# A change to a kernel

A Trainium2 kernel in Tile for eight cores. Each change is traced through the code before it is run; then its result is given, and at the end why.

## The inputs

From the reference program:

~~~python
D_MODEL = 1024
BATCH = 1
SEQ = 512
DEPTH = 2
GRID_W = 64
CTX_LEN = 256
HEAD_DIM = 64
NA_HEADS = 8
NA_WIDTH = NA_HEADS * HEAD_DIM
WIN_R = 8
WIN_C = 16
GQA_Q_HEADS = 8
GQA_KV_HEADS = 2
GQA_GROUP = GQA_Q_HEADS // GQA_KV_HEADS
GQA_WIDTH = GQA_Q_HEADS * HEAD_DIM
GQA_KV_WIDTH = GQA_KV_HEADS * HEAD_DIM
Q_BLOCK = 128
ROPE_THETA = 10000.0
ROT_AXIS = HEAD_DIM // 2
EPS = 1e-6
SPLIT_SIZES = (NA_WIDTH, NA_WIDTH, GQA_KV_WIDTH, GQA_KV_WIDTH,
               NA_WIDTH, GQA_WIDTH, NA_WIDTH, GQA_WIDTH, D_MODEL, D_MODEL)
KV_COLS = 2 * NA_WIDTH + 2 * GQA_KV_WIDTH
IN_COLS = sum(SPLIT_SIZES)
kernel_name = "hybrid_na_gqa_prefix_dit"
_drawn_inputs = setup_float32
def setup_float32(seed: int = 0) -> dict:
    key = jax.random.key(0)
    ks = jax.random.split(key, 16)
    f32 = jnp.float32
    nrm = lambda k, shape, s: jax.random.normal(k, shape, f32) * s
    return {
        "x": nrm(ks[0], (BATCH, SEQ, D_MODEL), 1.0),
        "c": nrm(ks[1], (BATCH, D_MODEL), 1.0),
        "ctx": nrm(ks[2], (BATCH, CTX_LEN, D_MODEL), 1.0),
        "c_ctx": nrm(ks[3], (D_MODEL,), 1.0),
        "w_ada": nrm(ks[4], (DEPTH, D_MODEL, 3 * D_MODEL), D_MODEL ** -0.5),
        "b_ada": nrm(ks[5], (DEPTH, 3 * D_MODEL), 0.02),
        "norm_g": 1.0 + nrm(ks[6], (DEPTH, D_MODEL), 0.05),
        "w_in": nrm(ks[7], (DEPTH, D_MODEL, IN_COLS), D_MODEL ** -0.5),
        "q_norm_a": 1.0 + nrm(ks[8], (DEPTH, HEAD_DIM), 0.05),
        "k_norm_a": 1.0 + nrm(ks[9], (DEPTH, HEAD_DIM), 0.05),
        "q_norm_b": 1.0 + nrm(ks[10], (DEPTH, HEAD_DIM), 0.05),
        "k_norm_b": 1.0 + nrm(ks[11], (DEPTH, HEAD_DIM), 0.05),
        "rpb": nrm(ks[12], (DEPTH, NA_HEADS, 2 * WIN_R - 1, 2 * WIN_C - 1), 0.1),
        "w_o_a": nrm(ks[13], (DEPTH, NA_WIDTH, D_MODEL), NA_WIDTH ** -0.5),
        "w_o_b": nrm(ks[14], (DEPTH, GQA_WIDTH, D_MODEL), GQA_WIDTH ** -0.5),
        "w_out": nrm(ks[15], (DEPTH, D_MODEL, D_MODEL), D_MODEL ** -0.5),
    }
def setup_float32(seed=0):
    import zlib
    import numpy as np
    out = dict(_drawn_inputs(seed))
    spreads = {}
    factors = {'b_ada': 3.645,
     'norm_g': 3.98,
     'q_norm_a': 8.0,
     'k_norm_a': 8.0,
     'q_norm_b': 8.0,
     'k_norm_b': 8.0,
     'rpb': 8.0}
    for name, (base, spread) in spreads.items():
        noise = np.random.default_rng([zlib.crc32(name.encode()), seed]).standard_normal(out[name].shape)
        drawn = base * np.exp(spread * noise) if base else spread * noise
        out[name] = __import__('jax').numpy.asarray(drawn.astype(out[name].dtype))
    for name, factor in factors.items():
        out[name] = (out[name] * factor).astype(out[name].dtype)
    return out
def setup_inputs():
    return {k: jnp.asarray(v).astype(jnp.bfloat16) for k, v in setup_float32(0).items()}
~~~

## The kernel

This version passes the check below.

~~~python
import numpy as np
import ml_dtypes
import concourse.tile as tile
import concourse.bass as bass
from concourse.libnrt import PhysicalAddress
from concourse.replica_groups import get_dma_mask_from_physical, logical_to_physical_core_id
from concourse import mybir
AF = mybir.ActivationFunctionType
OP = mybir.AluOpType
AX = mybir.AxisListType
BF, F32, F32R, F16 = mybir.dt.bfloat16, mybir.dt.float32, mybir.dt.float32r, mybir.dt.float16
ALL = ("core_a", "core_b", "hbm")
G = [list(range(8))]
SL = [(0, 3), (1, 5), (3, 7), (5, 8)]
XL = [(0, 4), (0, 6), (2, 8), (4, 8)]
XO = [0, 4, 10, 16]
NEG = -1e30
LO, HI, FULL = slice(0, 64), slice(64, 128), slice(0, 128)
def input_shard_spec():
    return {
        "ctx": (None, ALL, None),
        "w_ada": (None, None, ALL),
        "b_ada": (None, ALL),
        "rpb": (None, ALL, None, None),
    }
def _tables():
    cst = np.zeros((128, 512), np.float32)
    cst[:, 0:128] = np.eye(128)
    cst[:, 128:256] = 1.0 / 1024
    cst[0:64, 256:320] = 1.0 / 64
    cst[64:128, 320:384] = 1.0 / 64
    cst[0:64, 384:448] = np.eye(64)
    for h in range(2):
        for a in range(2):
            for j in range(16):
                cst[64 + a * 32 + h * 16 + j, 384 + 64 + h * 32 + a * 16 + j] = 1.0
    cst = cst.astype(ml_dtypes.bfloat16)
    inv = 1.0 / (10000.0 ** (np.arange(16, dtype=np.float32) / 16))
    rope = np.ones((64, 2, 72), np.float32)
    for a, sl in enumerate((slice(0, 8), slice(8, 72))):
        ang = np.arange(sl.stop - sl.start, dtype=np.float32)[None] * inv[:, None].astype(np.float32)
        for h in range(2):
            s = slice(h * 32 + a * 16, h * 32 + a * 16 + 16)
            rope[s, 0, sl] = np.cos(ang)
            rope[s, 1, sl] = np.sin(ang) if h == 0 else -np.sin(ang)
    p = np.arange(128)
    kc0 = (p // 64) * 8 + p % 8
    mask = np.full((128, 20, 8), NEG, np.float32)
    for kt in range(4):
        for s in range(*XL[kt]):
            qc = s * 8 + np.arange(8)
            cs = np.clip(qc - 8, 0, 48)
            kc = 16 * kt + kc0
            ok = (kc[:, None] >= cs[None]) & (kc[:, None] < cs[None] + 16)
            mask[:, XO[kt] + s - XL[kt][0], :] = np.where(ok, 0.0, NEG)
    late = np.zeros((128, 704), ml_dtypes.bfloat16)
    late[:, 0:256] = cst[:, 256:512]
    late[:, 256:416] = mask.reshape(128, 160).astype(ml_dtypes.bfloat16)
    late[64:128, 416:704] = rope.reshape(64, 144).view(ml_dtypes.bfloat16)
    return np.ascontiguousarray(cst[:, 0:256]), late.view(np.float32)
def kernel(tc, ins, outs):
    nc = tc.nc
    v, sc, gp, pe = nc.vector, nc.scalar, nc.gpsimd, nc.tensor
    out = outs[0]
    x, c, ctx, c_ctx = ins["x"], ins["c"], ins["ctx"], ins["c_ctx"]
    w_ada, b_ada, norm_g, w_in = ins["w_ada"], ins["b_ada"], ins["norm_g"], ins["w_in"]
    pid = nc.partition_id()
    cst_np, late_np = _tables()
    cst_d = nc.inline_tensor(cst_np, name="cst_d")
    late_d = nc.inline_tensor(late_np, name="late_d")
    zero_d = nc.inline_tensor(np.zeros((3, 47), ml_dtypes.bfloat16), name="zero_d")
    rscr = nc.dram_tensor("rscr", (1, 3 * 512), BF, kind="Internal")
    escr = nc.dram_tensor("escr", (2, 16, 15, 32), BF, kind="Internal")
    with tc.sbuf_pool(name="sb", bufs=1) as sb, tc.psum_pool(name="ps", bufs=1) as psp, \
            tc.manual_schedule():
        sc.preload_act_table_set("natural_log_exp_and_others")
        PS = psp.tile([128, 4096], F32, name="PS")
        def B(i):
            return PS[:, 512 * i:512 * i + 512]
        def T(shape, dt, name):
            return sb.tile(shape, dt, name=name)
        cv2 = T([128, 2, 8], BF, "cv2")
        wada = T([128, 2, 8, 384], BF, "wada")
        wsrc = w_ada.rearrange("l (p k) c -> l p k c", p=128)
        cst = T([128, 256], BF, "cst")
        latef = T([128, 352], F32, "late")
        late = latef[:].bitcast(BF)
        rows = T([32, 128], BF, "rows")
        rows2 = T([4, 128], BF, "rows2")
        xn_ = T([128, 1024], BF, "xn")
        xn = xn_[0:64]
        cn_ = T([128, 1024], BF, "cn")
        cn = cn_[0:32]
        nc.sync.dma_start(out=cv2[:, 0, :], in_=c[0, :].rearrange("(p k) -> p k", p=128))
        nc.scalar.dma_start(out=cv2[:, 1, :], in_=c_ctx[:].rearrange("(p k) -> p k", p=128))
        nc.sync.dma_start(out=wada[:, 0, 0:4], in_=wsrc[0, :, 0:4])
        nc.sync.dma_start(out=wada[:, 0, 4:8], in_=wsrc[0, :, 4:8])
        warm_ = T([128, 512], F16, "pt0")
        v.memset(rows[:], 0.0)
        v.memset(warm_[:], 0.0)
        gp.dma_start(out=rows[16:22, :], in_=b_ada[:, :].flatten().rearrange("(r p) -> r p", p=128))
        gp.dma_start(out=rows[0:16, :], in_=norm_g[:, :].flatten().rearrange("(r p) -> r p", p=128))
        gp.dma_start(out=bass.AP(rscr, 0, [[512, 3], [1, 47]]), in_=zero_d[:, :])
        gp.dma_start(out=bass.AP(rscr, 47, [[512, 2], [1, 465]]), in_=ins["rpb"][:, 0].rearrange("l a b -> l (a b)"))
        for r0, nm in ((0, "q_norm_"), (2, "k_norm_")):
            for i in range(2):
                gp.dma_start(out=rows2[r0:r0 + 2, 64 * i:64 * i + 64], in_=ins[nm + "ab"[i]][:, :])
        nc.scalar.dma_start(out=cst[:], in_=cst_d[:, :])
        nc.sync.dma_start(out=xn, in_=x[0].rearrange("(r c) d -> r c d", c=64)[:, bass.ds(pid * 8, 8), :])
        WC = {n: T([128, 8, w], BF, "WC" + n) for n, w in (("k", 128), ("q", 128), ("v", 128), ("z", 128), ("g", 256))}
        WF = {n: T([128, 8, w], F32R, "WF" + n) for n, w in (("k", 128), ("q", 128), ("v", 128), ("z", 128), ("g", 256))}
        WO = T([128, 8, 1024], BF, "WO")
        WOUT = T([128, 8, 1024], BF, "WOUT")
        COLS = {"k": [(0, 1, 64), (1024, 4, 64)], "q": [(1280, 1, 64), (1792, 1, 64)],
                "v": [(512, 1, 64), (1152, 4, 64)], "z": [(2304, 1, 64), (2816, 1, 64)],
                "g": [(3328, 1, 128), (4352, 1, 128)]}
        def load_win(l, names, part=(0, 1)):
            for nm in names:
                for i, (base, div, n) in enumerate(COLS[nm]):
                    if i not in part:
                        continue
                    off = (pid // div if div > 1 else pid) * n + base
                    nc.sync.dma_start(out=WC[nm][:, :, i * n:i * n + n],
                                      in_=w_in[l, :, bass.ds(off, n)].rearrange("(k p) c -> p k c", p=128))
        def conv(nm, e):
            if nm in "kq":
                e.tensor_copy(WF[nm][:, :, 0:64], WC[nm][:, :, 0:64])
                for h in range(2):
                    e.tensor_copy(WF[nm][:, :, 64 + 32 * h:96 + 32 * h].rearrange("p k (a j) -> p k a j", a=2),
                                  WC[nm][:, :, 64:128].rearrange("p k (a h j) -> p k h a j", a=2, h=2)[:, :, h])
            else:
                e.tensor_copy(WF[nm][:], WC[nm][:])
        def load_wo(l):
            for i in range(2):
                hs = slice(4 * i, 4 * i + 4)
                nc.sync.dma_start(out=WO[0:64, hs], in_=ins["w_o_a"][l].rearrange("(h p) c -> p h c", p=64)[:, hs])
                nc.sync.dma_start(out=WO[64:128, hs], in_=ins["w_o_b"][l].rearrange("(h p) c -> p h c", p=64)[:, hs])
        def load_wout(l):
            for i in range(4):
                hs = slice(2 * i, 2 * i + 2)
                nc.sync.dma_start(out=WOUT[:, hs], in_=ins["w_out"][l].rearrange("(k p) c -> p k c", p=128)[:, hs])
        nc.sync.dma_start(out=cn, in_=ctx[0])
        load_win(0, "kq")
        mask = late[:, 256:416].rearrange("p (s c) -> p s c", c=8)
        TB = [T([128, 8, 32], BF, f"TB{l}") for l in range(2)]
        def load_escr(l):
            nc.sync.dma_start(out=escr[l], in_=bass.AP(rscr, 39 + 512 * l, [[1, 16], [31, 15], [1, 32]]))
        def load_tb(l):
            for g2 in range(2):
                nc.sync.dma_start(out=TB[l][g2 * 64:g2 * 64 + 64].rearrange("p a b -> p (a b)"),
                                  in_=bass.AP(escr, (l * 16 + g2 * 8) * 480, [[32, 8], [480, 8], [1, 256]]))
        cf = T([128, 128], F32R, "cf")
        eps = T([128, 1], F32, "eps")
        vec = T([128, 32], F32, "vec")
        qkv = T([128, 4], F32, "qkv")
        rope = latef[:, 208:352].rearrange("p (f n) -> p f n", f=2)
        rg = T([128, 2, 2, 8], F32, "rg")
        XT = T([128, 8, 96], F32, "XT")
        XG = T([128, 8, 96], F32, "XG")
        c35 = T([128, 1], F32, "c35")
        QA, KA, QB, KB = (T([128, 768], F32R, n) for n in ("QA", "KA", "QB", "KB"))
        VA = T([128, 6, 128], F16, "VA")
        VB = T([128, 6, 128], F16, "VB")
        BIAS = T([128, 20, 8, 8], BF, "BIAS")
        MOD = [T([128, 8, 6], F32, f"MOD{l}") for l in range(2)]
        HF = [T([128, 8 * n, 8], F32R, f"HF{n}") for n in (64, 32)]
        AT = [T([128, 8, 96], F16, f"AT{l}") for l in range(2)]
        TG = [T([128, 8, 2, 96], F16, f"TG{l}") for l in range(2)]
        OUT_ = T([128, 8, 512], BF, "OUT")
        XR = xn_[:].bitcast(F32).rearrange("p (s f) -> p s f", s=8)
        xres = cn_[:].bitcast(F32)
        wfree = wada[:].rearrange("p a b c -> p (a b c)").bitcast(F32)
        gR = wfree[:, 0:512]
        gcol = wada[:].rearrange("p a b c -> p (a b c)")[:, 1024:2048].rearrange("p (i b m) -> p i b m", i=2, b=8)
        hv = [HF[q][:].rearrange("p (R t) b -> p R t b", R=8) for q in range(2)]
        ident, on1024, bd64 = cst[:, 0:128], cst[:, 128:256], cf[:]
        zt = T([128, 768], F32, "zt")
        rt = T([128, 2, 2, 512], F32, "rt")
        sq = T([128, 8, 96], BF, "sq")
        rs = T([128, 96], F32, "rs")
        ht = zt[:].rearrange("p (b t) -> p b t", b=8)
        hf = [T([128, n, 8], F32R, f"hf{n}") for n in (64, 32)]
        sqk = [T([128, 512], F32R, f"sqk{i}") for i in range(2)]
        rq = [T([128, 512], F32, f"rq{i}") for i in range(2)]
        pt = [warm_] + [T([128, 512], F16, f"pt{i}") for i in range(1, 6)]
        mm_ = T([128, 4], F32, "mm_")
        ma, mb, mc = (T([128, 4], BF, n) for n in ("ma", "mb", "mc"))
        mbc = T([128, 4], BF, "mbc")
        vt = T([128, 768], F16, "vt")
        sz = T([128, 768], F32, "sz")
        lnd = T([128, 768], F32, "lnd")
        t2 = [lnd[:, 0:512], zt[:, 0:512]]
        att = T([128, 768], F16, "att")
        tg = [T([128, 8, 2, n], F16, f"tg{n}") for n in (64, 32)]
        sg = [T([128, 512], F32, f"sg{i}") for i in range(2)]
        t1 = [t[:] for t in sg]
        m1 = [T([128, 4, 96], F16, f"m1{i}") for i in range(2)]
        m2 = [T([128, 4, 96], F16, f"m2{i}") for i in range(2)]
        mg = T([128, 8, 96], F16, "mg")
        xf = T([128, 8, 64], BF, "xf")
        xo = sq[:].rearrange("p b t -> p (b t)")[:, 0:512]
        v.memset(sz[:], 0.0)
        v.memset(lnd[:], 1.0)
        for e, t, q in ((v, QA, HI), (v, QB, LO), (gp, KA, HI), (gp, KB, LO)):
            e.tensor_copy(t[q, :], sz[q, :])
        gp.memset(BIAS[:], NEG)
        cs_ = T([128, 2, 8], F32, "cs_")
        ce = T([128, 2, 8], F32, "ce")
        chl = T([128, 4, 8], F16, "chl")
        v.memset(eps[:], 1e-6)
        v.memset(c35[:], 35.0)
        v.tensor_scalar(cs_[:], cv2[:], -1.0, 80.0, op0=OP.mult, op1=OP.min)
        sc.activation(ce[:], cs_[:], AF.Exp)
        sc.activation(KA[64:65, :], lnd[64:65, :], AF.Copy)
        sc.activation(KB[0:1, :], lnd[0:1, :], AF.Copy)
        v.tensor_scalar(ce[:], ce[:], 1.0, None, op0=OP.add)
        v.reciprocal(ce[:], ce[:])
        v.tensor_tensor(out=cs_[:], in0=cv2[:], in1=ce[:], op=OP.mult)
        v.tensor_copy(chl[:, 0:2], cs_[:])
        v.tensor_tensor(out=chl[:, 2:4], in0=cs_[:], in1=chl[:, 0:2], op=OP.subtract)
        def warm(n, lhsT, rhs, b=3):
            w = B(b)
            for i in range(n):
                pe.matmul(w[:, 0:rhs.free_size()], lhsT=lhsT, rhs=rhs, start=True, stop=True)
        v.memset(VA[:], 1.0)
        v.memset(VB[:], 1.0)
        warm(11, warm_[:, 0:128], warm_[:])
        shared = [t[:] for t in MOD + HF + AT + TG + [OUT_]] + [XR]
        with tc.collective(replica_groups=G, shared_outs=shared, sems=20) as cc:
            sems = iter(cc.sems)
            def bcast(dst, src, **kw):
                s = next(sems)
                inc = cc.remote_dma_broadcast_einops(dst, src, remote_sem=s, **kw)
                cc.wait_inc(s, inc, acquire=[dst])
            mods = {}
            def mod_part(l):
                mp = B(0 if l else 1)[:, 0:12].rearrange("p (b q) -> p b q", b=3)
                for b in range(3):
                    for k in range(8):
                        pe.matmul(mp[:, b], lhsT=wada[:, l, k, b * 128:b * 128 + 128], rhs=chl[:, :, k],
                                  start=(k == 0), stop=(k == 7))
                mm = T([128, 3, 4], F32, f"mm{l}")
                my = T([128, 3, 2], F32, f"my{l}")
                v.tensor_copy(mm[:], mp)
                v.tensor_tensor(out=my[:], in0=mm[:, :, 0:2], in1=mm[:, :, 2:4], op=OP.add)
                v.tensor_tensor(out=my[:], in0=my[:], in1=vec[:, 16 + 3 * l:19 + 3 * l].unsqueeze(2).to_broadcast([128, 3, 2]), op=OP.add)
                mods[f"my{l}"] = my
                bcast(MOD[l][:], my[:].rearrange("p a b -> p (a b)"), repeat="R p f -> S p R f")
            def mod_use(l):
                md = MOD[l][:].rearrange("p r (b q) -> p (r b) q", q=2)
                gs = T([128, 8, 2], F32, f"gs{l}")
                v.scalar_tensor_tensor(gs[:], md[:, 8:16], 1.0, vec[:, 8 * l:8 * l + 8].unsqueeze(2).to_broadcast([128, 8, 2]), op0=OP.add, op1=OP.mult)
                gth = T([128, 8, 2], F32, f"gth{l}")
                v.tensor_scalar(gth[:], md[:, 16:24], 0.5, None, op0=OP.mult)
                mods[l] = (md[:, 0:8], gs, gth)
            vps = B(4)
            pe.matmul(vps[:, 0:32], lhsT=rows[:], rhs=ident[0:32, 0:32], start=True, stop=True)
            v.tensor_copy(vec[:], vps[:, 0:32])
            mod_part(0)
            load_escr(0)
            load_win(0, "v", (0,))
            qb_ = T([128, 4], BF, "qb_")
            xps = PS[:, 2048:3072].rearrange("p (b t) -> p b t", b=8)
            for b in range(8):
                pe.matmul(xps[:, b, 0:64], lhsT=xn[:, b * 128:b * 128 + 128], rhs=ident[0:64, 0:64], start=True, stop=True)
            for b in range(8):
                pe.matmul(xps[:, b, 64:96], lhsT=cn[:, b * 128:b * 128 + 128], rhs=ident[0:32, 0:32], start=True, stop=True)
            for a, b in ((slice(0, 4), slice(4, 8)), (slice(4, 8), slice(0, 4))):
                sc.activation(sq[:, a], xps[:, a, 0:96], AF.Square)
                v.tensor_copy(XT[:, b], xps[:, b, 0:96])
            v.tensor_copy(WC["v"][0:1, 0, 64:65], mods["my0"][0:1, 0, 0:1])
            load_win(0, "v", (1,))
            nc.sync.dma_start(out=latef[:], in_=late_d[:, :])
            load_win(0, "z")
            load_tb(0)
            def make_qkv():
                v.tensor_copy(cf[:], late[:, 0:128])
                pr = B(6)
                pe.matmul(pr[:, 0:4], lhsT=rows2[:], rhs=ident[0:4, 0:4], start=True, stop=True)
                v.tensor_copy(qb_[:], pr[:, 0:4])
                pr2 = B(7)
                pe.matmul(pr2[:, 0:4], lhsT=late[:, 128:256], rhs=qb_[:], start=True, stop=True)
                v.tensor_scalar(qkv[:, 0:2], pr2[:, 0:2], 0.125, None, op0=OP.mult)
                v.tensor_copy(qkv[:, 2:4], pr2[:, 2:4])
            def scale_x(l, bs, q, e=v):
                s, n = (slice(64, 96), 32) if q else (slice(0, 64), 64)
                gs = mods[l][1]
                e.tensor_tensor(out=XG[:, bs, s], in0=XT[:, bs, s], in1=gs[:, bs, q:q + 1].to_broadcast([128, bs.stop - bs.start, n]), op=OP.mult)
            def norm_h(l):
                ms = B(1)
                for k in range(8):
                    pe.matmul(ms[:, 0:96], lhsT=on1024, rhs=sq[:, k], start=(k == 0), stop=(k == 7))
                sc.activation(rs[:], ms[:, 0:96], AF.Ln, bias=eps[:])
                sc.activation(rs[:], rs[:], AF.Exp, scale=-0.5)
                bc = lambda t, q, n: t[:, :, q:q + 1].to_broadcast([128, 8, n])
                if l == 0:
                    mod_use(0)
                    scale_x(0, slice(0, 8), 1)
                    xg0 = lambda: scale_x(0, slice(0, 8), 0)
                sh = mods[l][0]
                ctx_part = [(1, 0, slice(64, 96))]
                x_parts = [(0, 0, slice(0, 32)), (0, 32, slice(32, 64))]
                for q, t0, s in x_parts + ctx_part if l else ctx_part + x_parts:
                    if l == 0 and s.start == 0:
                        xg0()
                    d = hf[q][:, t0:t0 + 32].rearrange("p t b -> p b t")
                    v.tensor_tensor(out=ht[:, :, s], in0=XG[:, :, s], in1=rs[:, s].unsqueeze(1).to_broadcast([128, 8, 32]), op=OP.mult)
                    v.tensor_tensor(out=d, in0=ht[:, :, s], in1=bc(sh, q, 32), op=OP.add)
                def bcast_ctx():
                    bcast(hv[1].rearrange("p R t b -> p R (t b)"), hf[1][:].rearrange("p t b -> p (t b)"), repeat="R p f -> S p R f")
                if l == 0:
                    bcast_ctx()
                    conv("q", gp)
                for i in range(2):
                    ts = slice(32 * i, 32 * i + 32)
                    bcast(hv[0][:, :, ts].rearrange("p R t b -> p R (t b)"), hf[0][:, ts].rearrange("p t b -> p (t b)"), repeat="R p f -> S p R f")
                if l:
                    bcast_ctx()
                if l == 0:
                    warm(19, on1024, sq[:].rearrange("p b t -> p (b t)")[:, 0:512])
                    return
                wz = sq[:].rearrange("p b t -> p (b t)")[:, 0:512]
                warm(7, on1024, wz)
                xr = XR.rearrange("p s (b c) -> p s b c", b=8)
                xhl = t1[1].bitcast(BF).rearrange("p (i b s c) -> p i s b c", i=2, b=8, s=8)
                xhl_ = t1[1].bitcast(BF).rearrange("p (i b m) -> p i b m", i=2, b=8)
                v.tensor_copy(xhl[:, 0], xr)
                v.tensor_tensor(out=xhl[:, 1], in0=xr, in1=xhl[:, 0], op=OP.subtract)
                for dst, bank, src in ((gR, B(2), gcol), (xres, B(0), xhl_)):
                    if src is not gcol:
                        warm(3, on1024, wz)
                    for b in range(4):
                        for i in range(2):
                            for j in range(2):
                                pe.matmul(bank[64 * j:64 * j + 64, 128 * b:128 * b + 128], lhsT=src[:, i, 4 * j + b], rhs=ident, start=(i == 0), stop=(i == 1))
                    sc.activation(dst, bank, AF.Copy)
                warm(1, on1024, wz)
            def bias_tables(l):
                for kt in range(4):
                    s0, s1 = SL[kt]
                    o = XO[kt] + s0 - XL[kt][0]
                    n = s1 - s0
                    hi = 32 - (s0 - (2 * kt - 1)) * 8
                    src = TB[l][:, ::-1, hi - 8 * n:hi][:, :, ::-1].rearrange("p r (s c) -> p s r c", c=8)
                    gp.tensor_tensor(out=BIAS[:, o:o + n], in0=src,
                                     in1=mask[:, o:o + n].unsqueeze(2).to_broadcast([128, n, 8, 8]), op=OP.add)
            for l in range(2):
                cq = l == 0
                xc = lambda t: t[:, 0:512].rearrange("p (R t) -> p R t", R=8)
                if l == 0:
                    conv("k", gp)
                    norm_h(0)
                    conv("v", gp)
                    conv("z", gp)
                    bias_tables(0)
                    make_qkv()
                    sc.activation(WC["g"][0:1, 0, 0:1], HF[1][0:1, 0, 0:1].bitcast(F32), AF.Copy)
                    load_win(0, "g")
                    nc.sync.dma_start(out=wada[:, 1], in_=wsrc[1])
                    load_wo(0)
                    load_win(1, "kqvz")
                    load_wout(0)
                    load_escr(1)
                    load_tb(1)
                for j, gi in ((0, 2 + l), (1, l)):
                    v.tensor_scalar(rg[HI, j], rope[HI, :, 0:8], qkv[HI, gi:gi + 1], None, op0=OP.mult)
                    for a in range(2):
                        for i in range(2):
                            rr = rg[HI, j, a, 4 * i:4 * i + 4].unsqueeze(1).unsqueeze(3).to_broadcast([64, 8, 4, 8])
                            cc_ = rope[HI, a, 8:72].rearrange("p (s c) -> p s c", s=8).unsqueeze(2).to_broadcast([64, 8, 4, 8])
                            v.tensor_tensor(out=rt[HI, a, j, 256 * i:256 * i + 256].rearrange("p (s r c) -> p s r c", s=8, r=4),
                                            in0=rr, in1=cc_, op=OP.mult)
                def px(dst, nm, rhs, off=0):
                    for k in range(8):
                        pe.matmul(dst, lhsT=WF[nm][:, k, off:off + 128], rhs=rhs(k), start=(k == 0), stop=(k == 7))
                rc = lambda k: HF[1][:, :, k]
                rx = lambda i: (lambda k: hv[0][:, :, 32 * i:32 * i + 32, k])
                rfull = lambda k: HF[0][:, :, k]
                xi = lambda t, i: t.rearrange("p (R t) -> p R t", R=8)
                def kq(ps, rhs, q):
                    px(ps[:, 0:256], "k", rhs)
                    if q:
                        px(ps[:, 256:512], "q", rhs)
                def sumsq(n, i, r=None):
                    pe.matmul(B(5)[:, 0:n], lhsT=bd64, rhs=sqk[i % 2][:, 0:n], start=True, stop=True)
                    r = rq[i % 2][:, 0:n] if r is None else r
                    sc.activation(r, B(5)[:, 0:n], AF.Ln, bias=eps[:])
                    sc.activation(r, r, AF.Exp, scale=-0.5)
                def square(ps, n, i):
                    sc.activation(sqk[i % 2][:, 0:n], ps[:, 0:n], AF.Square)
                KQ = ((KA, KB, 2 + l, slice(0, 256)), (QA, QB, l, slice(256, 512)))
                def scale(dst, ps, r, cols, gi, part):
                    v.scalar_tensor_tensor(dst, ps[part, cols], qkv[part, gi:gi + 1], r[part, cols], op0=OP.mult, op1=OP.mult)
                r8 = lambda t: t.rearrange("p (R t) -> p R t", R=8)
                def scale3(dst, ps, r, cols, gi, part):
                    v.scalar_tensor_tensor(dst, r8(ps[part, cols]), qkv[part, gi:gi + 1], r8(r[part, cols]), op0=OP.mult, op1=OP.mult)
                def chunk(t, i, part):
                    return t[part, 0:512].rearrange("p (R h t) -> p R h t", R=8, h=2)[:, :, i, :]
                def rope_b(i, ps, raw=None):
                    o2 = lambda t: t.rearrange("p (a t) -> p a t", a=2)
                    a, b = slice(64, 96), slice(96, 128)
                    tb = lambda f, s: rt[s, f, :, 256 * i:256 * i + 256]
                    v.tensor_tensor(out=o2(t1[i][HI]), in0=o2(ps[HI]), in1=tb(0, HI), op=OP.mult)
                    e, ps = (v, ps) if raw is None else (gp, raw)
                    e.tensor_tensor(out=o2(t2[i][a]), in0=o2(ps[b]), in1=tb(1, b), op=OP.mult)
                    e.tensor_tensor(out=o2(t2[i][b]), in0=o2(ps[a]), in1=tb(1, a), op=OP.mult)
                    gp.tensor_tensor(out=t1[i][HI], in0=t1[i][HI], in1=t2[i][HI], op=OP.add)
                def rope_s(i, r):
                    for TA, TB_, gi, cols in KQ:
                        gp.tensor_tensor(out=chunk(TB_, i, HI), in0=r8(t1[i][HI, cols]), in1=r8(r[HI, cols]), op=OP.mult)
                def pieces(nm, out_, rhs, off, ks):
                    for k in ks:
                        pe.matmul(out_, lhsT=WF[nm][:, k, off:off + 128], rhs=rhs(k), start=(k == 0), stop=(k == 7))
                def sig_a(ps, e):
                    sc.activation(e, ps, AF.Relu, bias=c35[:])
                def sig_b(e):
                    sc.activation(e, e, AF.Exp, scale=-1.0, bias=c35[:])
                    sc.activation(e, e, AF.Ln, bias=1.0)
                def sig_c(dst, e):
                    sc.activation(dst, e, AF.Exp, scale=-1.0)
                def mrow(b, row, cm, e=None):
                    mr = B(b)
                    for t, m in enumerate(cm):
                        pe.matmul(mr[0:1, t * 128:t * 128 + 128], lhsT=m, rhs=ident, start=True, stop=True)
                def max_a(qt, b):
                    ps = B(b)
                    ks = range(max(0, 2 * qt - 1), min(8, 2 * qt + 3))
                    n = len(ks) * 64
                    q = QA[0:64, qt * 128:qt * 128 + 128]
                    k0 = min(ks[0], 4)
                    w0 = 0 if qt else 256
                    win = lambda a, b: ps[:, w0 + (a - k0) * 64:w0 + (b - k0) * 64]
                    pe.matmul(ps[:, 256 - w0:512 - w0], lhsT=q, rhs=KA[0:64, 512:768], start=True, stop=True)
                    pe.matmul(win(k0, k0 + 4), lhsT=q, rhs=KA[0:64, k0 * 64:k0 * 64 + 256], start=True, stop=False)
                    for kt in range(max(0, qt - 1), min(4, qt + 2)):
                        a, b = max(2 * kt, ks[0]), min(2 * kt + 2, ks[-1] + 1)
                        o = XO[kt] + 2 * qt - XL[kt][0]
                        pe.matmul(win(a, b), lhsT=BIAS[:, o:o + 2].rearrange("p a b c -> p (a b c)"),
                                  rhs=ident[:, a * 64 - kt * 128:b * 64 - kt * 128], start=False, stop=(b > ks[-1]))
                    r0 = (ks[0] - k0) * 64
                    v.reduce_max(ma[:, qt:qt + 1], ps[:, r0:r0 + 256 + n], axis=AX.X)
                def max_b(t, b, pc_):
                    q = QB[64:128, t * 128:t * 128 + 128]
                    pe.matmul(pc_, lhsT=q, rhs=KB[64:128, 512:768], start=True, stop=True)
                    pe.matmul(B(b), lhsT=q, rhs=KB[64:128, 0:512], start=True, stop=True)
                    v.reduce_max(mb[:, t:t + 1], B(b), axis=AX.X)
                def max_bc(t, ps):
                    v.reduce_max(mbc[:, t:t + 2], ps.rearrange("p (t k) -> p t k", t=2), axis=AX.X)
                def max_c(i, TQ, TK, part, b):
                    for t in range(2):
                        pe.matmul(B(b)[:, 256 * t:256 * t + 256], lhsT=TQ[part, 512 + t * 128:640 + t * 128], rhs=TK[part, 512:768], start=True, stop=True)
                def max_cr(i, b):
                    v.reduce_max(mc[:, 2 * i:2 * i + 2], B(b).rearrange("p (t k) -> p t k", t=2), axis=AX.X)
                def probs(i, b, TQ, TK, kt, q0, q1, bias):
                    n = q1 - q0
                    qs = q0 if n >= 256 else min(q0, 256)
                    st = B(b)[:, q0 - qs:q0 - qs + n]
                    pe.matmul(B(b)[:, 0:max(n, 256)], lhsT=TK[:, kt * 128:kt * 128 + 128], rhs=TQ[:, qs:qs + max(n, 256)], start=True, stop=(bias is None))
                    if bias is not None:
                        pe.matmul(st, lhsT=ident, rhs=bias, start=False, stop=True)
                    sc.activation(pt[i][:, 0:n], st, AF.Exp)
                KTS = (4, 5, 0, 1, 2, 3)
                def pa(i, b):
                    kt = KTS[i]
                    if kt < 4:
                        s0, s1 = SL[kt]
                        o = XO[kt] + s0 - XL[kt][0]
                        probs(i, b, QA, KA, kt, s0 * 64, s1 * 64, BIAS[:, o:o + s1 - s0].rearrange("p a b c -> p (a b c)"))
                    else:
                        probs(i, b, QA, KA, kt, 0, 512, None)
                def pva(i):
                    kt = KTS[i]
                    s0, s1 = SL[kt] if kt < 4 else (0, 8)
                    pe.matmul(oa[:, s0 * 64:s1 * 64], lhsT=VA[:, kt], rhs=pt[i][:, 0:(s1 - s0) * 64], start=(i == 0), stop=(i == 5))
                def pb(i, b):
                    probs(i, b, QB, KB, KTS[i], 0, 512, None)
                def pvb(i):
                    pe.matmul(ob[:, 0:512], lhsT=VB[:, KTS[i]], rhs=pt[i][:], start=(i == 0), stop=(i == 5))
                def inv(o_, num, den, cols):
                    sc.activation(lnd[num, cols], o_[den], AF.Ln)
                    sc.activation(lnd[num, cols], lnd[num, cols], AF.Exp, scale=-1.0)
                def gate(o_, num, cols):
                    v.tensor_tensor(out=sz[num, cols], in0=sz[num, cols], in1=o_[num], op=OP.mult)
                by_row = lambda t: t.rearrange("p (r s c) -> p s r c", r=8, s=8)
                by_col = lambda t: t.rearrange("p (s r c) -> p s r c", r=8, s=8)
                def post(num, cols):
                    f, g = (lambda t: t, lambda t: t) if cq else (by_row, by_col)
                    v.tensor_tensor(out=f(att[num, cols]), in0=g(lnd[num, cols]), in1=g(sz[num, cols]), op=OP.mult)
                nz = 768 if cq else 512
                X, XC = slice(0, 512), slice(512, 768)
                pc, p0, p1 = B(4), B(6), B(7)
                nc_ = 512 if cq else 256
                vt_, zw = PS[:, 0:768], PS[:, 1024:1792]
                raw = XG[:].rearrange("p b t -> p (b t)")[:, 0:512]
                half = lambda t, i: xi(t, 0)[:, :, 32 * i:32 * i + 32]
                zx = lambda i, ks: pieces("z", half(zw[:, X], i), rx(i), 0, ks)
                vx = lambda i, ks: pieces("v", half(vt_[:, X], i), rx(i), 0, ks)
                def scale_chunk(i, ps, r):
                    for TA, TB_, gi, cols in KQ:
                        scale3(chunk(TA, i, LO), ps, r, cols, gi, LO)
                    rope_s(i, r)
                if cq:
                    kq(pc, rc, cq)
                    square(pc, nc_, 0)
                    pieces("v", vt_[:, XC], rc, 0, range(0, 6))
                    sumsq(nc_, 0)
                    pieces("v", vt_[:, XC], rc, 0, range(6, 8))
                    kq(p0, rx(0), True)
                    square(p0, 512, 1)
                    sc.activation(raw[HI], p0[HI], AF.Copy)
                    for TA, TB_, gi, cols in KQ:
                        scale(TA[LO, XC], pc, rq[0], cols, gi, LO)
                        scale(TB_[HI, XC], pc, rq[0], cols, gi, HI)
                    pieces("z", zw[:, XC], rc, 0, range(0, 5))
                    px(p1[:, 0:256], "k", rx(1))
                    sumsq(512, 1)
                    rope_b(0, p0, raw)
                    px(p1[:, 256:512], "q", rx(1))
                    square(p1, 512, 0)
                    scale_chunk(0, p0, rq[1])
                    pieces("z", zw[:, XC], rc, 0, range(5, 8))
                    pieces("z", zw[:, X], rfull, 0, range(0, 2))
                    sumsq(512, 0)
                    rope_b(1, p1)
                    pieces("z", zw[:, X], rfull, 0, range(2, 8))
                    scale_chunk(1, p1, rq[0])
                else:
                    kq(p0, rx(0), True)
                    square(p0, 512, 1)
                    sc.activation(raw[HI], p0[HI], AF.Copy)
                    zx(0, range(0, 4))
                    sumsq(512, 1)
                    rope_b(0, p0, raw)
                    zx(0, range(4, 8))
                    kq(p1, rx(1), True)
                    square(p1, 512, 0)
                    scale_chunk(0, p0, rq[1])
                    zx(1, range(0, 4))
                    sumsq(512, 0)
                    rope_b(1, p1)
                    zx(1, range(4, 8))
                    kq(pc, rc, False)
                    square(pc, nc_, 1)
                    scale_chunk(1, p1, rq[0])
                    pieces("v", vt_[:, XC], rc, 0, range(0, 4))
                    rqc = vt[:].bitcast(F32)[:, 0:256]
                    sumsq(nc_, 1, rqc)
                    pieces("v", vt_[:, XC], rc, 0, range(4, 8))
                    scale(KA[LO, XC], pc, rqc, slice(0, 256), 2 + l, LO)
                    scale(KB[HI, XC], pc, rqc, slice(0, 256), 2 + l, HI)
                    vx(0, range(0, 8))
                zr = XG[:].rearrange("p b t -> p (b t)")
                sig_a(zw[:, 0:nz], zr[:, 0:nz])
                sc.activation(sz[:, 0:nz], zr[:, 0:nz], AF.Exp, scale=-1.0, bias=c35[:])
                sc.activation(sz[:, 0:nz], sz[:, 0:nz], AF.Ln, bias=1.0)
                sc.activation(sz[:, 0:nz], sz[:, 0:nz], AF.Exp, scale=-1.0)
                if l == 0:
                    conv("g", gp)
                gp.tensor_scalar(zr[:, 0:nz], zr[:, 0:nz], -35.0, None, op0=OP.add)
                gp.tensor_tensor(out=sz[:, 0:nz], in0=sz[:, 0:nz], in1=zr[:, 0:nz], op=OP.mult)
                gks = iter([(h, k) for h in range(2) for k in range(8)])
                gb = B(6) if cq else B(1)
                def fill(n):
                    for i, (h, k) in zip(range(n), gks):
                        pieces("g", gb if h else B(3), rfull, 128 * h, [k])
                def values(a, b):
                    if cq:
                        pieces("v", vt_[:, X], rfull, 0, range(a, b))
                    else:
                        vx(1, range(a, b))
                oa, ob, oc = B(0), B(2), B(1)
                if cq:
                    values(0, 3)
                hot = lambda n, b=3: None if cq else warm(n, on1024, sq[:].rearrange("p b t -> p (b t)")[:, 0:512], b)
                hot(2)
                for t in range(4):
                    max_a(t, 4 + t)
                max_b(0, 4, B(2)[:, 0:256])
                max_b(1, 5, B(2)[:, 256:512])
                max_bc(0, B(2))
                values(3, 5) if cq else values(0, 3)
                mrow(7, None, [ma[:, t:t + 1] for t in range(4)])
                sc.activation(QA[64:65, X], B(7)[0:1, :], AF.Copy, scale=-1.0)
                max_b(2, 4, B(3)[:, 0:256])
                values(5, 7) if cq else values(3, 8)
                max_b(3, 5, B(3)[:, 256:512])
                max_bc(2, B(3))
                v.tensor_tensor(out=mb[:], in0=mb[:], in1=mbc[:], op=OP.max)
                if cq:
                    values(7, 8)
                sc.activation(vt[:], vt_, AF.Copy)
                pa(0, 6)
                pa(1, 7)
                vp = vt_.rearrange("p (t c) -> p t c", t=6)
                for t in range(6):
                    pe.matmul(vp[:, t], lhsT=vt[:, t * 128:t * 128 + 128], rhs=ident, start=True, stop=True)
                sc.activation(VA[:, :, 0:64], vp[:, :, 0:64], AF.Copy)
                sc.activation(VB[:, :, 64:128], vp[:, :, 64:128], AF.Copy)
                mrow(4, None, [mb[:, t:t + 1] for t in range(4)])
                v.tensor_scalar(QB[0:1, X], B(4)[0:1, :], -1.0, None, op0=OP.mult)
                pa(2, 6)
                pa(3, 7)
                fill(1)
                pva(0)
                pva(1)
                pa(4, 6)
                pa(5, 7)
                fill(1)
                pva(2)
                pb(0, 4)
                if cq:
                    max_c(0, QA, KA, LO, 5)
                    max_cr(0, 5)
                    max_c(1, QB, KB, HI, 1)
                    max_cr(1, 1)
                pva(3)
                pb(1, 6)
                pva(4)
                pva(5)
                gate(oa, LO, X)
                v.reciprocal(lnd[LO, 0:256], oa[HI, 0:256])
                pb(2, 7)
                if cq:
                    mrow(1, None, [mc[:, t:t + 1] for t in range(4)])
                    sc.activation(QA[64:65, XC], B(1)[0:1, 0:256], AF.Copy, scale=-1.0)
                pvb(0)
                pb(3, 5)
                if cq:
                    sc.activation(QB[0:1, XC], B(1)[0:1, 256:512], AF.Copy, scale=-1.0)
                fill(int(cq))
                pvb(1)
                pb(4, 4)
                fill(int(cq))
                pvb(2)
                pb(5, 6)
                fill(int(cq))
                pvb(3)
                if cq:
                    ptc = [T([128, 512], F16, f"ptc{i}") for i in range(2)]
                    for i, b in ((0, 5), (1, 7)):
                        for j, (TQ, TK) in enumerate(((QA, KA), (QB, KB))):
                            pe.matmul(B(b)[:, 256 * j:256 * j + 256], lhsT=TK[:, 512 + i * 128:640 + i * 128], rhs=TQ[:, XC], start=True, stop=True)
                pvb(4)
                pvb(5)
                if cq:
                    for i, b in ((0, 5), (1, 7)):
                        sc.activation(ptc[i][:], B(b), AF.Exp)
                sc.activation(lnd[LO, 256:512], oa[HI, 256:512], AF.Ln)
                sc.activation(lnd[HI, X], ob[LO], AF.Ln)
                sc.activation(lnd[LO, 256:512], lnd[LO, 256:512], AF.Exp, scale=-1.0)
                sc.activation(lnd[HI, X], lnd[HI, X], AF.Exp, scale=-1.0)
                gate(ob, HI, X)
                post(LO, X)
                post(HI, X)
                bcast(AT[l][:, :, 0:64], att[:, X].rearrange("p (s f) -> p s f", s=8), rearrange="R p S f -> S p R f")
                if cq:
                    for j, V_ in enumerate((VA, VB)):
                        for i in range(2):
                            pe.matmul(oc[:, 256 * j:256 * j + 256], lhsT=V_[:, 4 + i], rhs=ptc[i][:, 256 * j:256 * j + 256], start=(i == 0), stop=(i == 1))
                    inv(oc[:, 0:256], LO, HI, XC)
                    inv(oc[:, 256:512], HI, LO, XC)
                    gate(oc[:, 0:256], LO, XC)
                    gate(oc[:, 256:512], HI, XC)
                    post(LO, XC)
                    post(HI, XC)
                    bcast(AT[l][:, :, 64:96], att[:, XC].rearrange("p (s f) -> p s f", s=8), rearrange="R p S f -> S p R f")
                v3 = lambda t: t.rearrange("p (s f) -> p s f", s=8)
                fill(16)
                if cq:
                    sc.activation(tg[0][:, :, 0, :], v3(B(3)), AF.Tanh, scale=0.5)
                    sc.activation(tg[0][:, :, 1, :], v3(gb), AF.Tanh, scale=0.5)
                    bcast(TG[l][:, :, :, 0:64], tg[0][:], rearrange="R p S j f -> S p R j f")
                else:
                    tgl = tg[0][:].rearrange("p r j f -> p (r j f)").rearrange("p (j f) -> p j f", j=2)
                    for j, ps in ((0, B(3)), (1, gb)):
                        sc.activation(by_row(tgl[:, j]), by_col(ps), AF.Tanh, scale=0.5)
                        bcast(TG[l][:, :, j, 0:64], tgl[:, j].rearrange("p (s f) -> p s f", s=8), rearrange="R p S f -> S p R f")
                if cq:
                    for j in range(2):
                        px(B(2)[:, 256 * j:256 * j + 256], "g", rc, 128 * j)
                    sc.activation(tg[1][:].rearrange("p s j f -> p j s f"), B(2).rearrange("p (j s f) -> p j s f", j=2, s=8), AF.Tanh, scale=0.5)
                    bcast(TG[l][:, :, :, 64:96], tg[1][:], rearrange="R p S j f -> S p R j f")
                    sc.activation(WC["g"][0:1, 0, 0:1], tg[1][0:1, 0, 0, 0:1], AF.Copy)
                    sc.activation(WC["g"][0:1, 0, 128:129], tg[1][0:1, 0, 0, 0:1], AF.Copy)
                    load_win(1, "g")
                if l == 0:
                    sc.preload_act_table_set("natural_log_exp_and_others")
                    mod_part(1)
                    GT = XG
                    for q, sl in ((0, slice(0, 64)), (1, slice(64, 96))):
                        gp.tensor_copy(GT[:, :, sl], mods[0][2][:, :, q:q + 1].to_broadcast([128, 8, sl.stop - sl.start]))
                    for nm in "kqvz":
                        conv(nm, gp)
                n = 96 if cq else 64
                oo = [[B(b).rearrange("p (b t) -> p b t", b=4) for b in bs] for bs in ((5, 7), (4, 6))]
                for b in range(8):
                    for h in range(8):
                        for i, r in ((0, LO), (1, HI)):
                            pe.matmul(oo[b // 4][i][:, b % 4, 0:n], lhsT=WO[r, h, b * 128:b * 128 + 128], rhs=AT[l][r, h, 0:n], start=(h == 0), stop=(h == 7))
                    if b % 4 == 3:
                        i = b // 4
                        bs = slice(4 * i, 4 * i + 4)
                        v.scalar_tensor_tensor(m1[i][:, :, 0:n], TG[l][:, bs, 0, 0:n], 1.0, oo[i][0][:, :, 0:n], op0=OP.add, op1=OP.mult)
                        v.scalar_tensor_tensor(m2[i][:, :, 0:n], TG[l][:, bs, 1, 0:n], 1.0, oo[i][1][:, :, 0:n], op0=OP.add, op1=OP.mult)
                        v.tensor_tensor(out=mg[:, bs, 0:n], in0=m1[i][:, :, 0:n], in1=m2[i][:, :, 0:n], op=OP.add)
                if l == 0:
                    mod_use(1)
                    g1 = mods[1][2][:, :, 0:1].to_broadcast([128, 8, 64])
                    v.tensor_copy(gcol[:, 0], g1)
                    v.tensor_tensor(out=gcol[:, 1], in0=g1, in1=gcol[:, 0], op=OP.subtract)
                    OT = [B(i)[:, 0:384].rearrange("p (b t) -> p b t", b=4) for i in range(2)]
                    for kh in range(2):
                        for b in range(8):
                            for k in range(4 * kh, 4 * kh + 4):
                                pe.matmul(OT[b // 4][:, b % 4], lhsT=WOUT[:, k, b * 128:b * 128 + 128], rhs=mg[:, k], start=(k == 0 and b % 4 == 0), stop=(k == 7 and b % 4 == 3))
                            if kh and b % 4 == 3:
                                i = b // 4
                                bs = slice(4 * i, 4 * i + 4)
                                t = lnd[:, 384 * i:384 * i + 384].rearrange("p (b t) -> p b t", b=4)
                                v.tensor_tensor(out=t, in0=OT[i], in1=GT[:, bs], op=OP.mult)
                                v.tensor_tensor(out=XT[:, bs], in0=XT[:, bs], in1=t, op=OP.add)
                                sc.activation(sq[:, bs], XT[:, bs], AF.Square)
                                for q in range(2):
                                    scale_x(1, bs, q, gp)
                                v.tensor_copy(t1[0].rearrange("p (r b c) -> p b r c", r=8, b=8)[:, bs], XT[:, bs, 0:64].rearrange("p b (r c) -> p b r c", r=8))
                    bcast(XR, t1[0].rearrange("p (s f) -> p s f", s=8), rearrange="R p S f -> S p R f")
                else:
                    for kh in range(2):
                        for c_ in range(2):
                            cs = slice(256 * c_, 256 * c_ + 256)
                            for k in range(4 * kh, 4 * kh + 4):
                                for j in range(2):
                                    pe.matmul(B(c_)[64 * j:64 * j + 64, 0:256], lhsT=mg[:, k, 0:64], rhs=WOUT[:, k, 512 * j + 256 * c_:512 * j + 256 * c_ + 256],
                                              start=(k == 0), stop=(k == 7))
                            if kh:
                                v.tensor_tensor(out=lnd[:, cs], in0=B(c_)[:, 0:256], in1=gR[:, cs], op=OP.mult)
                                v.tensor_tensor(out=xo[:, cs], in0=lnd[:, cs], in1=xres[:, cs], op=OP.add)
                    osem = [next(sems) for c_ in range(2)]
                    for arm in tc.SwitchCoreId([mybir.EngineType.Pool, mybir.EngineType.SP, mybir.EngineType.Activation]):
                        rank = arm.logical % 8
                        phys = lambda r: logical_to_physical_core_id(arm.logical - rank + r, arm.node_id_4, trn_type="TRN2")
                        dst = PhysicalAddress.from_phys(phys(0), node_id=arm.node_id_4)
                        cs = [slice(256 * c_, 256 * c_ + 256) for c_ in range(2)]
                        for c_ in range(2):
                            cc.remote_dma(OUT_[:, rank, cs[c_]], xo[:, cs[c_]], remote_sem=osem[c_], pid=dst.pnc, routing_id=dst.rid,
                                          dma_engine_mask=get_dma_mask_from_physical(arm.pa.phys, dst.phys))
                        if rank == 0:
                            inc = sum(get_dma_mask_from_physical(phys(r), dst.phys).bit_count() for r in range(8))
                            for c_ in range(2):
                                cc.wait_inc(osem[c_], inc, acquire=[OUT_[:, :, cs[c_]]])
                                for j in range(2):
                                    (nc.sync if j else nc.scalar).dma_start(out=out[0, :, 512 * j + 256 * c_:512 * j + 256 * c_ + 256].rearrange("(S q) d -> q S d", q=64),
                                                                            in_=OUT_[64 * j:64 * j + 64, :, cs[c_]])
                if l == 0:
                    norm_h(1)
                    bias_tables(1)
                    conv("g", gp)
                    gp.tensor_copy(WO[0:1, 0, 0:1], HF[0][0:1, 511, 0:1].bitcast(F32))
                    load_wo(1)
                    load_wout(1)
~~~

## The check

Each version is built for the chip and then run in the instruction-level simulator with its race detector on. The run must end, and the outputs must be finite and agree with the reference within bounds. A version can fail by a data race, a semaphore race, a deadlock, NaN or inf, wrong values, a read of memory that it has not written, or a refusal by the build. The simulator fills memory that was never written with NaN and refuses most reads of bytes that still belong to an earlier tile. Tile gives a tile its slot at its first write; tiles of one tag take their slots in the order in which the code first writes them, while other ready work may be reordered; a deadlock over slots is found when the kernel is built. The race detector takes semaphore waits and drains, with what follows from them, as order. Queue order serves between TensorE's matmuls and transposes, except in the row-tile case below; on another engine it does not order a compute instruction's write after an earlier compute instruction's read, whatever the distance. It also counts as data races, when nothing orders them, two engines on one PSUM bank and 32-partition quadrant, reads included; two matmuls from different row tiles of one tiling mode into one bank and quadrant; and two Pool instructions in which different Q7 cores both read or both write the same 16 partitions, the cores being counted from each operand's start partition. A wait on an engine's compute instruction covers its earlier compute instructions. Most reads of SBUF or PSUM bytes last written under another tensor's name are refused, padding included.

## Change 1, to the kernel above

~~~diff
--- before.py
+++ after.py
@@ -538,17 +538,15 @@
                     zx(1, range(0, 4))
                     sumsq(512, 0)
                     rope_b(1, p1)
-                    zx(1, range(4, 8))
                     kq(pc, rc, False)
                     square(pc, nc_, 1)
                     scale_chunk(1, p1, rq[0])
-                    pieces("v", vt_[:, XC], rc, 0, range(0, 4))
+                    zx(1, range(4, 8))
                     rqc = vt[:].bitcast(F32)[:, 0:256]
                     sumsq(nc_, 1, rqc)
-                    pieces("v", vt_[:, XC], rc, 0, range(4, 8))
+                    pieces("v", vt_[:, XC], rc, 0, range(0, 8))
                     scale(KA[LO, XC], pc, rqc, slice(0, 256), 2 + l, LO)
-                    scale(KB[HI, XC], pc, rqc, slice(0, 256), 2 + l, HI)
-                    vx(0, range(0, 8))
+                    vx(0, range(0, 4))
                 zr = XG[:].rearrange("p b t -> p (b t)")
                 sig_a(zw[:, 0:nz], zr[:, 0:nz])
                 sc.activation(sz[:, 0:nz], zr[:, 0:nz], AF.Exp, scale=-1.0, bias=c35[:])
@@ -572,17 +570,18 @@
                 if cq:
                     values(0, 3)
                 hot = lambda n, b=3: None if cq else warm(n, on1024, sq[:].rearrange("p b t -> p (b t)")[:, 0:512], b)
-                hot(2)
-                for t in range(4):
+                for t in (0, 1, 2, 3) if cq else (1, 2, 3, 0):
                     max_a(t, 4 + t)
+                    if t == 1 and not cq:
+                        scale(KB[HI, XC], pc, rqc, slice(0, 256), 2 + l, HI)
                 max_b(0, 4, B(2)[:, 0:256])
                 max_b(1, 5, B(2)[:, 256:512])
                 max_bc(0, B(2))
-                values(3, 5) if cq else values(0, 3)
+                values(3, 5) if cq else vx(0, range(4, 8))
                 mrow(7, None, [ma[:, t:t + 1] for t in range(4)])
                 sc.activation(QA[64:65, X], B(7)[0:1, :], AF.Copy, scale=-1.0)
                 max_b(2, 4, B(3)[:, 0:256])
-                values(5, 7) if cq else values(3, 8)
+                values(5, 7) if cq else values(0, 8)
                 max_b(3, 5, B(3)[:, 256:512])
                 max_bc(2, B(3))
                 v.tensor_tensor(out=mb[:], in0=mb[:], in1=mbc[:], op=OP.max)
@@ -618,7 +617,7 @@
                 pva(4)
                 pva(5)
                 gate(oa, LO, X)
-                v.reciprocal(lnd[LO, 0:256], oa[HI, 0:256])
+                v.reciprocal(lnd[LO, 0:384], oa[HI, 0:384])
                 pb(2, 7)
                 if cq:
                     mrow(1, None, [mc[:, t:t + 1] for t in range(4)])
@@ -645,12 +644,11 @@
                 if cq:
                     for i, b in ((0, 5), (1, 7)):
                         sc.activation(ptc[i][:], B(b), AF.Exp)
-                sc.activation(lnd[LO, 256:512], oa[HI, 256:512], AF.Ln)
+                inv(oa[:, 384:512], LO, HI, slice(384, 512))
                 sc.activation(lnd[HI, X], ob[LO], AF.Ln)
-                sc.activation(lnd[LO, 256:512], lnd[LO, 256:512], AF.Exp, scale=-1.0)
                 sc.activation(lnd[HI, X], lnd[HI, X], AF.Exp, scale=-1.0)
+                post(LO, X)
                 gate(ob, HI, X)
-                post(LO, X)
                 post(HI, X)
                 bcast(AT[l][:, :, 0:64], att[:, X].rearrange("p (s f) -> p s f", s=8), rearrange="R p S f -> S p R f")
                 if cq:
~~~

### Trace

1. Hunks in order.
 - Hunk 1 (layer 1 only, the `else` of `cq`): `zx(1, range(4, 8))` moves after `scale_chunk(1, p1, rq[0])` (bank 2). The context `pieces("v", vt_[:, XC], ...)` becomes one run of 8 after `sumsq` (bank 1). `scale(KB[HI, XC], pc, ...)` leaves. `vx(0, ...)` shrinks to k=0..3 (bank 0).
 - Hunk 2: `hot(2)` goes (bank 3). The layer 1 `max_a` order is 1, 2, 3, 0 (banks 5, 6, 7, 4), with the KB scale after t=1. `vx(0, range(4, 8))` and `values(0, 8)` take the two value places.
 - Hunk 3: the reciprocal covers `lnd[LO, 0:384]` from `oa[HI, 0:384]`, in both layers.
 - Hunk 4: `inv(oa[:, 384:512], LO, HI, slice(384, 512))` replaces the Ln/Exp over 256:512, and `post(LO, X)` precedes `gate(ob, HI, X)`.

2. Does the split z group survive? `zw = PS[:, 1024:1792]`, so `zw[:, X]` is bank 2. `zx(0)` ends with stop before `zx(1, range(0, 4))` begins with start at k=0. That start clears the written bits of bank 2, which harms nothing because `zx(0)` adds no more. Before k=4..7 now come `sumsq` into `B(5)`, `kq(pc, rc, False)` into `B(4)[:, 0:256]`, and ACT, Vector and Pool work. No other matmul starts in bank 2, so k=4..7 add onto k=0..3. `sig_a(zw[:, 0:nz], ...)` with nz=512 stands later in the code and depends on the last of them.

3. Does the reordered PE stream block on ACT or Vector in a cycle? PE: kq(pc), zx(1, 4..8), `sumsq` matmul, v context, vx(0, 0..3), max_a(1). The `sumsq` matmul needs `sqk[1]` from `square(pc, nc_, 1)`, which needs only kq(pc). It also overwrites `B(5)`, whose Ln belongs to the earlier `sumsq(512, 0)`, already on ACT's queue ahead of that square. ACT next does Ln and Exp into rqc, then `sig_a`, whose bank 2 data comes from zx, earlier on PE. Every wait points backward in the code.

4. Value accumulation in bank 0. `vt_ = PS[:, 0:768]`; XC lies in bank 1 columns 0:256, X is bank 0. `vx(0, range(0, 4))` opens a group in the first half of each R block: start at k=0, no stop. Until `vx(0, range(4, 8))`, PE issues max_a into 5, 6, 7, 4; max_b(0) into 2 and 4; max_b(1) into 2 and 5. None starts in bank 0, so the bits stay set. Then `values(0, 8)` is `vx(1, range(0, 8))`, whose k=0 start clears bank 0's bits after vx(0) has ended; data stays, as the Trainium skill's PSUM page says. Each half gets k=0..7 exactly once, and `sc.activation(vt[:], vt_, AF.Copy)` reads afterwards. The operands `HF[0]` and `WF["v"]` are not rewritten in between.

5. Does the moved KB scale still find its inputs? It reads `pc[HI, 0:256]` (bank 4) and `rqc[HI]`, the bytes of `vt`. With order 1, 2, 3, 0, bank 4 is written by max_a(0), last of the four; the scale is coded after t=1. Under the old order t=0 would have overwritten bank 4 first; the new tuple avoids that. rqc is next overwritten by the Copy into `vt`, later in the code and through the same tile, so the write is made to wait for the Vector read.

6. Who needs KB[HI, XC]? The first reader in layer 1 is max_b(0): `rhs=KB[64:128, 512:768]`, coded after the loop. max_a reads only QA, KA, BIAS and ident, and `scale(KA[LO, XC], ...)` stayed before. The names rqc and pc exist in the `else` branch, and the call is guarded by `t == 1 and not cq`.

7. Can Vector and PE lock around that scale? Vector: KA scale, reduce(1), KB scale, reduce(2), reduce(3), reduce(0). PE: max_a(1), max_a(2), max_a(3), max_a(0), the last waiting for the KB scale on bank 4. The KB scale is behind reduce(1), which needs only max_a(1). max_a(2) and max_a(3) take banks 6 and 7, whose readers (the `rope_b` and `scale_chunk` Vector reads of p0, p1) are coded earlier. No cycle forms.

8. Bank conflicts and row tiles. max_a works from rows 0:64, max_b from rows 64:128. max_a(0) and max_b(0) now follow closely on bank 4. Between them `v.reduce_max(ma[:, qt:qt + 1], ...)` reads bank 4, and max_b's write waits for that read, which itself waited for max_a(0). max_b(1) on bank 5 likewise waits for reduce(1). On bank 2, max_b waits for `sig_a`; the earlier writer used all 128 rows. The Vector KB scale on bank 4 has no ACT neighbour there: square finished before rqc could exist.

9. Removing `hot(2)`: did anything rest on its writes to bank 3? max_b(2) and max_b(3) write columns 0:256 and 256:512 with start=True before `max_bc(2, B(3))` reads all 512, and `fill` begins at k=0 with start. The earlier bank 3 writer is the full-row `warm` of `norm_h(1)`, not another row tile of a 64-row mode. Only the clock loses something.

10. `mrow(7, ...)` reads ma[:, 0..3]. Columns are indexed by qt, so the order 1, 2, 3, 0 still fills all four. It writes bank 7 after reduce(3).

11. Column coverage of lnd[LO]. Reciprocal: 0:384. `inv`: o_ = oa[:, 384:512], o_[HI] is [64, 128], destination `lnd[LO, 384:512]` also [64, 128]; Ln, then Exp with scale -1. Together 0:512, no gap or overlap. The reciprocal follows pva(5) and has one PSUM input, SBUF output. Denominators come from `v.memset(VA[:], 1.0)` in columns 64:128, the same values the Ln path took, so the result differs only by rounding.

12. Could bank 0 be overwritten before the late Ln? Layer 0's next writer is mod_part(1), whose `mp` is `B(0)`, coded later; layer 1's is the final product into `B(c_)`, later too. Vector's read and ACT's read of oa share bank 0 and the upper quadrants, and Tile orders same-bank pairs within PS. lnd's other use, `t2[0]`, touches only HI rows in `rope_b(0)`, earlier.

13. `post(LO, X)` before `gate(ob, HI, X)`: post needs lnd[LO] (reciprocal plus ACT's Exp) and sz[LO], updated by `gate(oa, LO, X)`. The second gate writes only sz[HI], and `post(HI, X)` still follows it. ACT's work on lnd[HI] does not depend on Vector's post, so no cycle. The bcast of att follows both posts.

14. Weighing: the riskiest new access is the late Vector read of bank 4 and rqc by the KB scale. It is closed by the tuple `(1, 2, 3, 0)`, which puts the bank 4 writer after it, and by the Copy into `vt` being coded later. The open groups in banks 0 and 2 see no foreign start. No fault was found; the forecast is a pass, the remainder being unseen scheduling details.

Verdict before the run: it passes the check (chance of passing: 92 in 100).

### Result

The version passed the check.

## Why change 1 passed

A near version produced NaN or inf:

~~~text
concourse.bass_interp.WorkerFailure: Worker process crashed during simulation: 1 (exit code 1), 3 (exit code 1), 7 (exit code 1)
Worker 1 raised bass_rust.NonfiniteError: pt0_123 has 1 nonfinite elements, 0.00152587890625%
(The other workers' errors are in this exception's `raised`, and on stderr.)
~~~

From that version to this one:

~~~diff
--- before.py
+++ after.py
@@ -571,5 +571,5 @@
                     values(0, 3)
                 hot = lambda n, b=3: None if cq else warm(n, on1024, sq[:].rearrange("p b t -> p (b t)")[:, 0:512], b)
-                for t in range(4):
+                for t in (0, 1, 2, 3) if cq else (1, 2, 3, 0):
                     max_a(t, 4 + t)
                     if t == 1 and not cq:
~~~

The place most easily broken is the moved `scale(KB[HI, XC], pc, rqc, ...)`. It reads `pc[HI, 0:256]`, and `pc` is `B(4)`. `max_a(t, 4 + t)` with t=0 also writes `B(4)`: its context matmul fills columns 0:256 and its window columns 256:512. The tuple `(1, 2, 3, 0)` puts the scale, coded after t=1, before t=0, so Tile makes the bank 4 write wait for that read.

The near version keeps `range(4)`. There t=0 overwrites bank 4, and the scale after t=1 turns attention scores into the context keys. Every access is still ordered, so no race is reported. The wrong keys feed `max_b` and `pb(0, 4)`, which has `KTS[0]` = 4 and writes `pt[0]`, the tile named `pt0`. The message names one nonfinite element of `pt0_123`, and 1 of 128 × 512 = 65536 is 0.0015…%, as printed.

Likely mechanism, which the message does not name: the row maximum `mb` is bf16, so for very large scores its rounding leaves an exponent beyond f16's range.

The rule is from the code: program order fixes which value a read gets, and dependency tracking only preserves that order.

On a chip. No chip run of this version is shown, and a pass in the simulator leaves that open.

The trace in hindsight. The forecast was right. Step 5 decided it: "the old order t=0 would have overwritten bank 4 first; the new tuple avoids that" is what the near run shows. Two steps have inexact words. Step 8 says that `max_a` works from rows 0:64, but its matmuls with `lhsT=BIAS[:, o:o + 2]`, the last into each bank, use all 128 rows; the wait for the reduce covers them too. Step 12 speaks of "lnd's other use, `t2[0]`"; `lnd` has more uses, among them `v.memset(lnd[:], 1.0)` and the Copies from it into KA and KB, coded long before, and `inv` on XC, `t = lnd[:, 384 * i:384 * i + 384]` in layer 0 and `lnd[:, cs]` in layer 1, these three coded after the late Ln and Exp, so the conclusion stands. The pass settles for the simulator the split z and value groups of steps 2 and 4 and the row-tile order of step 8.

To carry over. When a read of a PSUM bank moves into a loop that reuses banks, find the trip that writes that bank and check that the read is coded before it; tracked dependencies keep the coded order, even a wrong one.
